# A change to a kernel

A Trainium2 kernel in raw Bass. Each change is traced through the code before it is run; then its result is given, and at the end why.

## The inputs

From the reference program:

~~~python
D_MODEL = 2048
BATCH = 1
SEQ = 256
DEPTH = 1
MIX_WIDTH = D_MODEL
DIFF_WIDTH = MIX_WIDTH // 2
SB_WIDTH = MIX_WIDTH - DIFF_WIDTH
DIFF_HEADS = 4
DIFF_QK_DIM = DIFF_WIDTH // (2 * DIFF_HEADS)
DIFF_V_DIM = 2 * DIFF_QK_DIM
SB_HEADS = 8
SB_HEAD_DIM = SB_WIDTH // SB_HEADS
D_FF = ((8 * D_MODEL // 3 + 255) // 256) * 256
ROPE_THETA = 500000.0
ROPE_DIM = DIFF_QK_DIM // 4
Q_BLOCK = 128
EPS = 1e-5
DIFF_QK_COLS = DIFF_HEADS * DIFF_QK_DIM
DIFF_V_COLS = DIFF_HEADS * DIFF_V_DIM
IN_COLS = 4 * DIFF_QK_COLS + DIFF_V_COLS + 3 * SB_WIDTH
kernel_name = "hybrid_diffattn_stickbreaking_macaron"
_drawn_inputs = setup_inputs
def setup_inputs(seed: int = 0) -> dict:
    key = jax.random.key(seed)
    ks = jax.random.split(key, 24)
    f32 = jnp.float32
    nrm = lambda k, shape, s: jax.random.normal(k, shape, f32) * s
    gain = lambda k, n: 1.0 + 0.01 * jax.random.normal(k, (DEPTH, n), f32)
    return {
        "x": jax.random.normal(ks[0], (BATCH, SEQ, D_MODEL), f32),
        "ffn1_norm": gain(ks[1], D_MODEL),
        "ffn1_w_gate": nrm(ks[2], (DEPTH, D_MODEL, D_FF), D_MODEL ** -0.5),
        "ffn1_w_up": nrm(ks[3], (DEPTH, D_MODEL, D_FF), D_MODEL ** -0.5),
        "ffn1_w_down": nrm(ks[4], (DEPTH, D_FF, D_MODEL), D_FF ** -0.5),
        "mix_norm": gain(ks[5], D_MODEL),
        "w_in": nrm(ks[6], (DEPTH, D_MODEL, IN_COLS), D_MODEL ** -0.5),
        "q_norm": gain(ks[7], DIFF_QK_DIM),
        "k_norm": gain(ks[8], DIFF_QK_DIM),
        "lambda_q1": nrm(ks[9], (DEPTH, DIFF_QK_DIM), 0.1),
        "lambda_k1": nrm(ks[10], (DEPTH, DIFF_QK_DIM), 0.1),
        "lambda_q2": nrm(ks[11], (DEPTH, DIFF_QK_DIM), 0.1),
        "lambda_k2": nrm(ks[12], (DEPTH, DIFF_QK_DIM), 0.1),
        "subln": gain(ks[13], DIFF_V_DIM),
        "w_out": nrm(ks[14], (DEPTH, MIX_WIDTH, D_MODEL), MIX_WIDTH ** -0.5),
        "ffn2_norm": gain(ks[15], D_MODEL),
        "ffn2_w_gate": nrm(ks[16], (DEPTH, D_MODEL, D_FF), D_MODEL ** -0.5),
        "ffn2_w_up": nrm(ks[17], (DEPTH, D_MODEL, D_FF), D_MODEL ** -0.5),
        "ffn2_w_down": nrm(ks[18], (DEPTH, D_FF, D_MODEL), D_FF ** -0.5),
        "final_norm": gain(ks[19], D_MODEL),
    }
def setup_inputs(seed=0):
    import zlib
    import numpy as np
    out = dict(_drawn_inputs(seed))
    spreads = {}
    factors = {'ffn1_norm': 8.0,
     'mix_norm': 5.838,
     'q_norm': 23.653,
     'k_norm': 23.969,
     'lambda_q1': 3.513,
     'subln': 64.0,
     'ffn2_norm': 44.51,
     'final_norm': 33.894,
     'lambda_q2': 6.841,
     'lambda_k2': 3.734}
    for name, (base, spread) in spreads.items():
        noise = np.random.default_rng([zlib.crc32(name.encode()), seed]).standard_normal(out[name].shape)
        drawn = base * np.exp(spread * noise) if base else spread * noise
        out[name] = __import__('jax').numpy.asarray(drawn.astype(out[name].dtype))
    for name, factor in factors.items():
        out[name] = (out[name] * factor).astype(out[name].dtype)
    return out
~~~

## The kernel

This version passes the check below. Parts that the changes do not touch are left out, as marked.

~~~python
from contextlib import ExitStack
import concourse.bass as bass
from concourse import mybir
F32 = mybir.dt.float32
F32R = mybir.dt.float32r
ALU = mybir.AluOpType
ACT = mybir.ActivationFunctionType
AX_X = mybir.AxisListType.X
P = 128
STRIP = 256
EPS = 1e-5
LAMBDA_INIT = 0.2
# ... lines 13 to 20 left out
NORM_MIX, NORM_FFN2, NORM_FINAL = 1, 2, 3
# ... lines 22 to 27 left out
def hybrid_layer(nc, x_t, params, consts, ffn1_gate, ffn1_up, ffn1_down, w_in, w_out,
                 ffn2_gate, ffn2_up, ffn2_down, out_t):
    D = w_out.shape[1]
    FF = ffn1_gate.shape[1]
    T = x_t.shape[2]
    KB = D // P
    NS = D // STRIP
# ... lines 35 to 44 left out
    def plan_ffn(gate, up, down, norm_in, norm_out):
        nonlocal s, g, r, part_at, moved_at
        for part, (f0, n) in enumerate(ff_parts):
# ... lines 48 to 58 left out
            else:
                common["last_moved"] = moved_at
                turns = last or (part == 1 and norm_out == NORM_FINAL)
# ... lines 62 to 73 left out
    for n, ph in enumerate(phases):
# ... lines 75 to 110 left out
    before = {}
    for n, step in enumerate(order):
        before[step] = {next(e for e in reversed(order[:n]) if b in banks_of(e))
                        for b in banks_of(step) if any(b in banks_of(e) for e in order[:n])}
    with ExitStack() as ctx:
        def sbuf(name, shape, dt=F32):
            return ctx.enter_context(nc.sbuf_tensor(name, [P, *shape], dt))
        def sem(name):
            return ctx.enter_context(nc.semaphore(name))
        x_res = sbuf("x_res", [NS, 2, T])
# ... lines 121 to 126 left out
        squares = sbuf("squares", [2, 2, T])
        square_sum = sbuf("square_sum", [2, T])
        mean_sq = sbuf("mean_sq", [4])
        diag = sbuf("diag", [2, P])
        rstd = sbuf("rstd", [T])
        rstd_tok = sbuf("rstd_tok", [2])
# ... lines 133 to 136 left out
        const = lambda name: const_sb[:, const_at[name][0]:const_at[name][1]]
# ... lines 138 to 154 left out
        normed = sbuf("normed", [2, 2, T])
        silu_out = normed[:, :, :, :].rearrange("p t a n -> p t (a n)")
        h_blocks = h_split[:, :, :, :, :].rearrange("p (i s) k h t -> p i (s k) h t", s=2)
        turned_32 = head_out[:, :, :, :].rearrange("p a b n -> p (a b n)").rearrange("p (q b t j) -> p q b t j", q=4, b=4, t=2)
        hidden_moved = lo_sum[:, :, :, :].rearrange("p a b n -> p (a b n)").rearrange("p (a b t j) -> p a b t j", a=4, b=4, t=2)
# ... lines 160 to 178 left out
        flat = lambda tile, lo: tile.rearrange("p a b -> p (a b)")[:, lo:lo + 1024].rearrange("p (t n) -> p t n", t=2)
        delta = [qk[:, 2 * i:2 * i + 2, :, :].rearrange("p h b n -> p h (b n)") for i in range(2)] + \
                [v[:, :, :, :].rearrange("p b h n -> p b (h n)"), flat(prob[:, 0:3, :], 0)]
# ... lines 182 to 188 stand in the diff
        x_landed = [sem(f"x_landed{n}") for n in range(NS)]
        params_landed = sem("params_landed")
        norm_consts_landed = sem("norm_consts_landed")
# ... lines 192 to 199 left out
        out_written = sem("out_written")
# ... lines 201 to 208 left out
        hidden_32 = sem("hidden_32")
        hidden_landed = sem("hidden_landed")
# ... lines 211 to 214 left out
        res_done = sem("res_done")
        first_squared = sem("first_squared")
        squared = sem("squared")
        x_hi_made = sem("x_hi_made")
        x_ready = sem("x_ready")
        squares_added = sem("squares_added")
# ... lines 221 to 224 left out
        norm_spread_done = sem("norm_spread_done")
        norm_ready = sem("norm_ready")
        prepared = sem("prepared")
        lam_ready = sem("lam_ready")
        last_block = sem("last_block")
# ... lines 230 to 235 stand in the diff
        v_ready = sem("v_ready")
        qk_squared = sem("qk_squared")
        rope_turned = sem("rope_turned")
# ... lines 239 to 330 left out
        def _(sp):
            moves = {}
            for ph in phases:
                source = weights_of(ph)
                def group_chunk(i, j):
                    c = 2 * ph["s0"] + 8 * i + j
                    sp.wait_ge(lo_made, 2 * c + 2 + 2 * (isinstance(c, int) and c == 6))
# ... lines 338 to 346 stand in the diff
                def group_chunks(i):
                    for j in range(8):
                        group_chunk(i, j)
                        at_first = isinstance(i, int) and i == 0
                        if j == 5 and not at_first:
                            move_turned(ph["moved"] + i)
                        if at_first:
                            for count in moves.pop(2 * ph["s0"] + j, ()):
                                move_turned(count)
                def wide_chunks(i):
                    for q in range(ph["chunks"]):
                        c = 2 * ph["s0"] + ph["chunks"] * i + q
                        sp.wait_ge(lo_made, 2 * c + 2)
# ... lines 360 to 366 stand in the diff
                    for j in range(4):
                        c = 2 * ph["s0"] + 4 * i + j
                        sp.wait_ge(lo_made, 2 * c + 2)
                        if ph["kind"] == "mix" and 2 * i < WIDE:
                            dst = w_raw[:, j, :].rearrange("p (k s n) -> p k s n", s=2, n=STRIP)
                            for h, done in enumerate((wide_landed[j], landed[j])):
                                sp.dma_start(dst[:, :, h, :], source(i, j)(h)).then_inc(done, 16)
# ... lines 374 to 377 left out
                        sp.dma_start(dst, source(i, j)).then_inc(landed[j], 16)
# ... lines 379 to 381 left out
                elif ph is phases[0]:
                    for k in range(4):
                        sp.dma_start(x_res[:, k // 2, k % 2, :], x_t[:, k, :]).then_inc((x_landed if k % 2 else x_block_landed)[k // 2], 16)
                        for w in range(2):
                            dst = w_raw[:, w, :].rearrange("p (k n) -> p k n", n=2 * STRIP)
                            sp.dma_start(dst[:, k:k + 1, :], source(0, 4 * w)[:, k:k + 1, :]).then_inc(
                                landed[w] if k == 3 else piece_landed[2 * k + w], 16)
                    for j in range(2, 8, 2):
                        for st in range(j, j + 2):
                            sp.dma_start(x_res[:, st, :, :], x_t[:, 2 * st:2 * st + 2, :]).then_inc(x_landed[st], 16)
                        for w in range(2):
                            group_chunk(0, j + w)
                        if j == 2:
                            sp.dma_start(const_sb[:, 0:FIRST_CONSTS], consts[:, 0:FIRST_CONSTS]).then_inc(norm_consts_landed, 16)
                    sp.dma_start(const_sb[:, FIRST_CONSTS:], consts[:, FIRST_CONSTS:]).then_inc(consts_landed, 16)
# ... lines 397 to 402 left out
                elif ph["kind"] == "wide":
                    for i in range(4):
                        wide_chunks(i)
                elif ph["kind"] == "residual":
                    loop(sp, ph["bodies"], four_chunks)
            for n, (lo, hi) in enumerate(OUT_PARTS):
# ... lines 409 to 415 stand in the diff
            def power(out, in_, done):
                nc.gpsimd.tensor_tensor(out, in_, const("minus_half").broadcast_to(out.shape), ALU.pow).then_inc(done, 1)
            def norm_rstd(n):
                pool.wait_ge(norm_mean, n + 1)
                power(rstd_tok[:, :], mean_sq[:, 0:2], norm_power)
# ... lines 421 to 430 left out
            out_power(0)
            for n in range(6, 8):
                qk_power(n)
# ... lines 434 to 439 stand in the diff
            nc.scalar.activation(warm[:, 1:2], nc.const_aps.tensor(1.0, (P, 1)), ACT.Copy)
            def hi_part(c, slot, kn, h):
                half = kn * STRIP // 2
                nc.scalar.activation(w_split[:, slot % 2, 0, h * half:(h + 1) * half],
                                     w_raw[:, slot, h * half:(h + 1) * half], ACT.Copy).then_inc(hi_made, 1)
# ... lines 445 to 452 left out
            def copy_lo(s, j, factor):
                bank = 2 * j
# ... lines 455 to 458 left out
            def x_hi_parts(strip, n):
                for b in range(2):
                    ins = nc.scalar.activation(x_split[:, strip, b, 0, :], x_res[:, strip, b, :], ACT.Copy,
                                               scale=gain_by_strip[:, n, strip, b:b + 1])
                ins.then_inc(x_hi_made, 1)
            def square_and_hi(q, strip, j, n, out=squares):
# ... lines 465 to 471 stand in the diff
                    for b in range(2):
                        ins = nc.scalar.activation(x_res[:, strip, b, :], x_res[:, strip, b, :], ACT.Copy,
                                                   scale=gain_by_strip[:, n, strip, b:b + 1])
                    ins.then_inc(x_hi_made, 1)
            gain_by_strip = param("gain").rearrange("p (n s b) -> p n s b", n=4, b=2)
            act.wait_ge(params_landed, 16)
            def first_squares_of(strips):
                for st in strips:
                    nc.scalar.activation(first_squares[st], x_res[:, st, :, :], ACT.Square).then_inc(first_squared, 1)
            for k in range(4):
                st, b = k // 2, k % 2
                act.wait_ge((x_landed if b else x_block_landed)[st], 16)
                nc.scalar.activation(x_split[:, st, b, 0, :], x_res[:, st, b, :], ACT.Copy,
                                     scale=gain_by_strip[:, 0, st, b:b + 1]).then_inc(x_hi_made if b else entry_x_hi, 1)
                for w in range(2):
                    act.wait_ge(landed[w] if k == 3 else piece_landed[2 * k + w], 16)
                    cols = slice(2 * STRIP * k, 2 * STRIP * (k + 1))
                    nc.scalar.activation(w_split[:, w, 0, cols], w_raw[:, w, cols], ACT.Copy).then_inc(
# ... lines 490 to 504 left out
            def turned_high(part, i):
                act.wait_ge(hidden_turned, part + 1)
                nc.scalar.activation(h_blocks[:, i, :, 0, :], psum[:, 6:8, :].rearrange("p s (k t) -> p (s k) t", k=2),
                                     ACT.Copy).then_inc(hidden_hi, 1)
            def moved_high(moved, i):
                act.wait_ge(hidden_landed, 256 * moved)
# ... lines 511 to 514 left out
            def ffn_in(ph):
                def body(i):
# ... lines 517 to 522 left out
                    for j in range(8):
# ... lines 524 to 533 left out
                        if j == (6 if zero else 3):
                            act.wait_ge(chunk_used, used_value(2 * s + j))
                            if at_first and ph["entry"]:
                                act.wait_ge(norm_power, ph["norm"] + 1)
                            if not zero:
                                act.wait_ge(hidden_done, g)
                            for t in range(2):
                                ins = nc.scalar.activation(silu_out[:, t, :], psum[:, t, :], ACT.Silu, scale=rstd_tok[:, t:t + 1])
                            ins.then_inc(silu_done, 1)
                loop(act, ph["bodies"], body, first=True, last=ph["kn"] != ph["next_kn"])
            def group_norm(ph, i):
# ... lines 545 to 550 stand in the diff
                        c = 2 * ph["s0"] + ph["chunks"] * i + q + 2
                        if i + q == 0 and ph["g0"] is None:
# ... lines 553 to 567 stand in the diff
                    act.wait_ge(last_squared, 2)
                    for b in range(2):
                        ins = nc.scalar.activation(x_res[:, NS - 1, b, :], x_res[:, NS - 1, b, :], ACT.Copy,
                                                   scale=gain_by_strip[:, n, NS - 1, b:b + 1])
                    ins.then_inc(x_hi_made, 1)
                def norm_part(strip, j):
                    act.wait_ge(res_done, ph["r0"] + strip + 1)
# ... lines 575 to 602 left out
            def sb_hi_parts(p):
                act.wait_ge(sb_values_done, p + 1)
                nc.scalar.activation(h_split[:, 4 + p, :, 0, :], psum[:, 4:6, 0:256], ACT.Copy).then_inc(sb_hi, 1)
            def mix(ph):
# ... lines 607 to 616 left out
                def evict_first(m):
                    s = ph["s0"] + m
                    bank = 2 * (m // 2 % 2)
# ... lines 620 to 633 left out
                def qk_gain(n):
                    act.wait_ge(qk_turned, n + 1)
                    kind = (n % 4) // 2
                    nc.scalar.activation(qk[:, n % 4, :, :], psum[:, qk_bank(n), :].rearrange("p (h t) -> p h t", h=2),
                                         ACT.Copy, scale=rest_gain[:, kind:kind + 1]).then_inc(qk_ready, 1)
# ... lines 639 to 660 left out
                def turn_copy(p):
                    act.wait_ge(turned, p + 1)
                    nc.scalar.activation(prob_t[:, :, :], psum[:, 4:6, 0:384], ACT.Copy).then_inc(turn_copied, 1)
# ... lines 664 to 677 left out
                def sb_logs(p):
# ... lines 679 to 682 left out
                    nc.scalar.activation(z, got, ACT.Copy, scale=SCALE).then_inc(sb_z, 1)
# ... lines 684 to 687 left out
                def sb_soft_high(p):
                    act.wait_ge(sb_soft, 2 * p + 2)
                    nc.scalar.activation(soft_split[:, 0, :, :], softplus, ACT.Copy).then_inc(sb_soft_hi, 1)
# ... lines 691 to 713 left out
                for m, (kind, n, _) in enumerate(mix_strips):
                    s = ph["s0"] + m
                    for half in range(2):
# ... lines 717 to 720 left out
                        elif half:
                            if kind == "sb_qk":
                                copy_lo(s, m % 2, 1.0)
                            else:
                                act.wait_ge(chunk_used, used_value(2 * s + 1))
                                act.wait_ge(psum_freed, freed_value(s - 1))
                                act.wait_ge(norm_power, NORM_MIX + 1)
                                for b in range(2):
                                    ins = nc.scalar.activation(lo_sum[:, m % 2, b, :], psum[:, 2 * (m % 2) + b, 256:512],
# ... lines 730 to 738 stand in the diff
                        for task, p in after[cc]:
                            task(p)
# ... lines 741 to 746 stand in the diff
        @block.vector
        def _(dve):
            dve.sem_inc(lo_made, LO_CREDIT)
# ... lines 750 to 759 left out
            def add_halves(s, j):
                bank = 2 * j
                dve.wait_ge(lo_copied, copied_value(s))
                nc.vector.tensor_tensor(strip_sum[:, j, :, :], psum[:, bank:bank + 2, 0:256], lo_sum[:, j, :, :],
                                        ALU.add).then_inc(psum_freed, 1)
                dve.wait_ge(psum_freed, freed_value(s))
            def x_lo_parts(q, strip, n):
                dve.wait_ge(x_hi_made, q + 1)
                for b in range(2):
                    ins = stt(x_split[:, strip, b, 1, :], x_res[:, strip, b, :], gain_by_strip[:, n, strip, b:b + 1],
                              x_split[:, strip, b, 0, :].bitcast(F32), ALU.mult, ALU.subtract)
# ... lines 771 to 782 stand in the diff
                dve.wait_ge(norm_done, n + 1)
                nc.vector.tensor_scalar(mean_sq[:, 0:2], psum[:, 4:6, 0], 1.0 / D, EPS, ALU.mult, ALU.add).then_inc(norm_mean, 1)
                if n != NORM_FINAL:
                    clear_sum()
            def norm_diagonal(n):
                dve.wait_ge(norm_power, n + 1)
                nc.vector.tensor_tensor(diag[:, :, :], const("ident").unsqueeze(1).broadcast_to([P, 2, P]),
                                        rstd_tok[:, :].unsqueeze(2).broadcast_to([P, 2, P]), ALU.mult).then_inc(norm_diag, 1)
            def eps_means():
                dve.wait_ge(norm_mean, NORM_MIX + 1)
                nc.vector.tensor_scalar(eps_mean[:, :, :], mean_sq[:, 0:2].unsqueeze(2).broadcast_to([P, 2, 2]), EPS, None,
                                        ALU.mult).then_inc(eps_ready, 1)
                dve.wait_ge(eps_ready, 1)
            def norm_copy(n):
                dve.wait_ge(norm_spread_done, 1)
                nc.vector.tensor_copy(rstd[:, :], psum[:, 6, 0:T]).then_inc(norm_ready, 1)
                dve.wait_ge(norm_ready, 1)
            dve.wait_ge(params_landed, 16)
            def add_first_squares(strips):
                for st in strips:
                    dve.wait_ge(first_squared, st + 1)
                    if st > 1:
                        dve.wait_ge(squares_added, st + 1)
                    nc.vector.tensor_tensor(square_sum[:, :, :], first_squares[0] if st == 1 else square_sum[:, :, :],
                                            first_squares[st], ALU.add).then_inc(squares_added, 3 if st == 1 else 1)
            for k in range(4):
                st, b = k // 2, k % 2
                dve.wait_ge(x_hi_made if b else entry_x_hi, st + 1)
                stt(x_split[:, st, b, 1, :], x_res[:, st, b, :], gain_by_strip[:, 0, st, b:b + 1],
                    x_split[:, st, b, 0, :].bitcast(F32), ALU.mult, ALU.subtract).then_inc(x_ready if b else entry_x_ready, 1)
# ... lines 813 to 828 left out
            nc.vector.tensor_tensor(lam_in[:, :], lam[:, :, 0], lam[:, :, 1], ALU.mult).then_inc(lam_ready, 1)
            nc.vector.tensor_scalar(subln_gain[:, :], param("subln"), 1.0 - LAMBDA_INIT, None, ALU.mult)
            def prepare():
# ... lines 832 to 840 left out
                for n, name in enumerate(("tri", "ones")):
                    nc.vector.tensor_copy(sum_weights[:, n, :], const(name)).then_inc(sum_weights_made, 1)
# ... lines 843 to 847 left out
            def finish_lambda():
# ... lines 849 to 851 left out
                nc.vector.tensor_scalar(neg_lam[:, :], lam_diff[:, :], -LAMBDA_INIT, None, ALU.add).then_inc(lam_ready, 1)
# ... lines 853 to 864 left out
            def turn_blocks(s):
# ... lines 866 to 869 left out
                ins.then_inc(hidden_32, 1)
            def ffn_in(ph):
                def body(i):
# ... lines 873 to 876 left out
                    for j in range(8):
# ... lines 878 to 901 left out
                        if j == 0 and at_first and ph["entry"] and ph["norm"]:
                            group_x_lo(ph["after"], 2)
                            group_x_lo(ph["after"], 3)
                        if j == 1 and at_first and ph["entry"] and ph["norm"]:
                            group_sums(ph["after"], 2)
                            group_sums(ph["after"], 3)
                        if j == 1 and at_first and ph["after"] is not None and ph["after"]["turns"] and ph["after"]["norm"] is None:
                            x_from_moved(ph["after"], 3)
                        if j == 2 and at_first and ph["entry"] and ph["norm"]:
# ... lines 911 to 916 stand in the diff
                    x_lo_parts(8 * ph["norm"] + 2 * i + j, 2 * i + j, ph["norm"])
# ... lines 918 to 923 stand in the diff
                nc.vector.tensor_tensor(strips, psum[:, 6:8, :].rearrange("p s (k t) -> p s k t", k=2), strips, ALU.add).then_inc(res_done, 1)
            def x_from_moved(ph, i):
                dve.wait_ge(hidden_landed, 256 * (ph["moved"] + i + 1))
                for t in range(2):
                    blocks = x_blocks[:, 4 * i:4 * i + 4, t * P:(t + 1) * P].rearrange("p b (a j) -> p b a j", a=4)
                    ins = nc.vector.tensor_tensor(blocks, hidden_moved[:, :, :, t, :].rearrange("p a b j -> p b a j"), blocks, ALU.add)
                ins.then_inc(res_done, 1)
            def wide(ph):
                for i in range(4):
                    bank = 2 * (i % 2)
                    sums = hidden_tok if ph["g0"] is None else delta[i]
                    by_move = ph["turns"] and (i < 3 or ph["norm"] is None)
                    for q in range(ph["chunks"]):
                        c = 2 * ph["s0"] + ph["chunks"] * i + q + 2
                        if q == ph["chunks"] - 1:
                            dve.wait_ge(chunk_used, used_value(c - 2))
                            for t in range(2):
# ... lines 941 to 945 left out
                                else:
                                    ins = stt(sums[:, t, :], got, ph["factor"], sums[:, t, :], ALU.mult, ALU.add)
                                ins.then_inc(*((psum_freed, freed_steps(ph)[i]) if t else (delta_made, 1)))
                        elif i + q == 0 and ph["g0"] is None:
                            sb_lo_parts(3)
                        elif i + q == 0 and not ph["all_moved"]:
                            turned_low(ph["groups"] - 1, ph["g0"] + ph["groups"] - 1)
                        if not (q == ph["chunks"] - 1 and by_move and ph["g0"] is None):
# ... lines 954 to 960 stand in the diff
                                dve.wait_ge(psum_freed, ph["s0"] + FREED_CREDIT + sum(freed_steps(ph)[:i + 1]))
                            for t in range(2):
                                from_ = (psum[:, bank + t, :] if ph["g0"] is None else sums[:, t, :])
                                ins = nc.vector.transpose(turned_32[:, :, :, t, :].rearrange("p q b j -> p b q j"),
                                                          from_.rearrange("p (b q j) -> p b q j", b=4, q=4))
                                if ph["g0"] is None and t == 1:
                                    ins.then_inc(psum_freed, freed_steps(ph)[i])
                            if ph["g0"] is None:
                                dve.wait_ge(psum_freed, ph["s0"] + FREED_CREDIT + sum(freed_steps(ph)[:i + 1]))
                                dve.sem_inc(hidden_32, 1)
# ... lines 971 to 977 stand in the diff
                n = ph["norm"]
                def body(i):
                    at_start = isinstance(i, int) and i == 0
                    at_end = isinstance(i, int) and i == ph["bodies"] - 1
                    for j in range(2):
# ... lines 983 to 992 left out
                        if n == NORM_FINAL and at_end and j:
                            for block, done in enumerate(((last_block, 1), (chunk_used, used_value(2 * s + 1)))):
                                dve.wait_ge(*done)
                                stt(x_res[:, strip, block, :], psum[:, 2 * j + block, 0:256], ph["factor"], x_res[:, strip, block, :],
                                    ALU.mult, ALU.add).then_inc(last_added, 1)
                            continue
                        dve.wait_ge(lo_copied, copied_last(s))
                        stt(x_res[:, strip, :, :], psum[:, 2 * j:2 * j + 2, 0:256], ph["factor"], x_res[:, strip, :, :],
                            ALU.mult, ALU.add).then_inc(psum_freed, 1)
# ... lines 1002 to 1004 left out
                        nc.vector.tensor_tensor(x_res[:, strip, :, :], x_res[:, strip, :, :], lo_sum[:, j, :, :],
                                                ALU.add).then_inc(res_done, 1)
# ... lines 1007 to 1013 left out
            def mix(ph):
# ... lines 1015 to 1017 left out
                def qk_rope(n):
# ... lines 1019 to 1025 left out
                    nc.vector.tensor_tensor(turned_sin[:, n % 2, :, :, 16:32], u[:, :, :, 0:16], table(1, 16, 32),
                                            ALU.mult).then_inc(qk_products, 1)
                def qk_means(n):
                    dve.wait_ge(qk_squared, n + 1)
                    stt(head_mean[:, n % 2, :].rearrange("p (b h) -> p b h", b=2),
                        head_sq[:, n % 2, :].rearrange("p (b h) -> p b h", b=2), 1.0 / P, eps_mean[:, :, :],
                        ALU.mult, ALU.add).then_inc(qk_mean_done, 1)
                    j = qk_strip[n] % 2
                    dve.wait_ge(qk_products, n + 1)
                    nc.vector.tensor_tensor(by_head(j)[:, :, :, 0:32], turned_cos[:, n % 2, :, :, :], turned_sin[:, n % 2, :, :, :],
                                            ALU.add).then_inc(qk_roped, 1)
                def qk_normalize(n):
# ... lines 1038 to 1042 left out
                    nc.vector.tensor_tensor(normed[:, n % 2, :, :].rearrange("p b (h d) -> p b h d", h=2), by_head(j),
                                            head_rstd[:, n % 2, :].rearrange("p (b h) -> p b h", b=2).unsqueeze(3).broadcast_to(
                                                [P, 2, 2, P]), ALU.mult).then_inc(qk_normed, 1)
                def masked(p):
                    dve.wait_ge(scores_done, p + 1)
                    mask = const("causal").unsqueeze(1).broadcast_to([P, 4, 384])
                    stt(prob[:, :, :], psum[:, 4:8, 0:384], SCALE, mask, ALU.mult, ALU.add).then_inc(scored, 1)
                def maxima(p):
# ... lines 1051 to 1057 left out
                    nc.vector.tensor_scalar(neg_max[:, :, :], seg_max[:, :, 0:2], -1.0, None, ALU.mult).then_inc(max_step, 1)
                def inverses(p):
# ... lines 1060 to 1065 left out
                    nc.vector.tensor_scalar(inv_sum[:, 2:4, :], inv_sum[:, 2:4, :], neg_lam[:, 0:1], None,
                                            ALU.mult).then_inc(weight_step, 1)
# ... lines 1068 to 1079 left out
                def out_normalize(p):
                    dve.wait_ge(out_power_done, p + 1)
                    nc.vector.tensor_tensor(head_out[:, :, :, :], psum[:, 6:8, :].rearrange("p h (b d) -> p h b d", b=2),
                                            out_rstd[:, :].rearrange("p (h b) -> p h b", h=2).unsqueeze(3).broadcast_to(
                                                [P, 2, 2, T]), ALU.mult).then_inc(out_normed, 1)
# ... lines 1085 to 1095 left out
                def sb_softplus(p):
                    dve.wait_ge(sb_log, 2 * p + 2)
                    stt(softplus, z, 0.0, softplus, ALU.max, ALU.add).then_inc(sb_soft, 1)
                    dve.wait_ge(sb_soft, 2 * p + 1)
                    nc.vector.tensor_tensor(diagonals(softplus), diagonals(softplus), on_diagonals("strict"),
                                            ALU.mult).then_inc(sb_soft, 1)
# ... lines 1102 to 1105 left out
                def sb_exponent(p):
# ... lines 1107 to 1109 left out
                    nc.vector.tensor_tensor(diagonals(sb_weight), diagonals(sb_weight), on_diagonals("strict_neg"),
                                            ALU.add).then_inc(sb_expo, 1)
# ... lines 1112 to 1138 left out
                def mix_scale(n, j):
                    nc.vector.tensor_tensor(qk[:, n % 2, :, :], strip_sum[:, j, :, :], both(rstd[:, :]),
                                            ALU.mult).then_inc(mix_scaled, 1)
                def evict_second(m):
                    s = ph["s0"] + m
                    bank = 2 * (m // 2 % 2)
# ... lines 1145 to 1156 left out
                for m, (kind, n, _) in enumerate(mix_strips):
                    s = ph["s0"] + m
                    j = m % 2
                    for half in range(2):
# ... lines 1161 to 1178 left out
                        for task, p in early[cc]:
                            task(p)
                        if cc == 3:
# ... lines 1182 to 1190 stand in the diff
                            group_sums(ph["after"], 3)
                        if cc == 4:
                            norm_copy(NORM_MIX)
# ... lines 1194 to 1202 left out
            dve.wait_ge(norm_spread_done, 2)
            dve.wait_ge(x_hi_made, 8 * NORM_FINAL + NS)
            for lo, hi in OUT_PARTS:
                nc.vector.tensor_tensor(x_blocks[:, lo:hi, :], x_blocks[:, lo:hi, :],
                                        psum[:, 6, 0:T].unsqueeze(1).broadcast_to([P, hi - lo, T]), ALU.mult).then_inc(out_ready, 1)
        @block.tensor
        def _(pe):
            pe.sem_inc(chunk_used, USED_CREDIT)
            mm = nc.tensor.matmul
# ... lines 1212 to 1263 left out
            def wait_banks(kind, n):
                for e in sorted(before[(kind, n)]):
                    pe.wait_ge(*bank_freed[e[0]](e[1]))
# ... lines 1267 to 1279 stand in the diff
                        for t in range(2):
                            ins = add(squares[:, 1, b, :], t, False, b == 1)
                ins.then_inc(norm_done, 1)
            def norm_spread(n):
                pe.wait_ge(norm_diag, 1)
                wait_banks("norm_spread", n)
                mm(psum[:, 6, 0:T], const("ones"), diag[:, :, :].rearrange("p b t -> p (b t)"),
                   start=True, stop=True).then_inc(norm_spread_done, 1)
# ... lines 1288 to 1303 left out
                        ins = nc.tensor.transpose(psum[:, 6 + k // 2, at:at + P], hidden_tok[:, b, k * P:(k + 1) * P], const("ident"))
                ins.then_inc(hidden_turned, 1)
            def x_turn(n):
                pe.wait_ge(psum_freed, freed_value((mix_s0 if n == 0 else phases[7]["s0"] + NS) - 1))
# ... lines 1308 to 1312 left out
                        ins = nc.tensor.transpose(psum[:, 6 + k // 2, at:at + P], source[:, b, k * P:(k + 1) * P], const("ident"))
                ins.then_inc(x_turned, 1)
            def wide_chunk(c, slot, bank, quarter, left=None, count=KB, waits=None, during=None, second_lo=1):
# ... lines 1316 to 1351 left out
            def ffn_in(ph):
                def body(i):
# ... lines 1354 to 1364 left out
                    for j in range(8):
                        if j == 4:
                            pe.wait_ge(psum_freed, s + 2)
                        waits = None if not entry or j > 3 else x_waits(ph["norm"])
# ... lines 1369 to 1501 left out
            def lambda_sums(_):
                pe.wait_ge(lam_ready, 1)
                wait_banks("lambda", 0)
                mm(psum[:, 4, 0:2], const("ones"), lam_in[:, :], start=True, stop=True).then_inc(lam_ones, 1)
# ... lines 1506 to 1529 left out
                if ph is phases[2]:
                    turn_rope()
            norm(NORM_FINAL)
            pe.wait_ge(norm_power, NORM_FINAL + 1)
            wait_banks("norm_spread", NORM_FINAL)
            for b in range(2):
                ins = mm(psum[:, 6, b * P:(b + 1) * P], rstd_tok[:, b:b + 1].broadcast_to([P, P]), const("ident"),
                         start=True, stop=True)
            ins.then_inc(norm_spread_done, 1)
def _constants():
    import numpy as np
    key, tok = np.arange(P), np.arange(256)
    c = {"ones": np.ones((P, P)), "ident": np.eye(P), "tri": key[:, None] >= key[None, :]}
    diag = np.where(key[:, None] >= key[None, :], 0.0, NEG)
    c["causal"] = np.concatenate([diag, np.zeros((P, P)), diag], axis=1)
    after = key[None, :] > key[:, None]
# ... lines 1546 to 1572 left out
    out = nc.dram_tensor("out_t", (P, blocks, tokens), F32, kind="ExternalOutput").ap()
# ... lines 1574 to 1577 left out
~~~

## The check

Each version is built for the chip and then run in the instruction-level simulator with its race detector on. The run must end, and the outputs must be finite and agree with the reference within bounds. A version can fail by a data race, a semaphore race, a deadlock, NaN or inf, wrong values, a read of memory that it has not written, or a refusal by the build. The simulator fills memory that was never written with NaN and refuses most reads of bytes that still belong to an earlier tile. The race detector takes semaphore waits and drains, with what follows from them, as order. Queue order serves between TensorE's matmuls and transposes, except in the row-tile case below; on another engine it does not order a compute instruction's write after an earlier compute instruction's read, whatever the distance. It also counts as data races, when nothing orders them, two engines on one PSUM bank and 32-partition quadrant, reads included; two matmuls from different row tiles of one tiling mode into one bank and quadrant; and two Pool instructions in which different Q7 cores both read or both write the same 16 partitions, the cores being counted from each operand's start partition. A wait on an engine's compute instruction covers its earlier compute instructions. Most reads of SBUF or PSUM bytes last written under another tensor's name are refused, padding included.

## Change 1, to the kernel above

~~~diff
--- before.py
+++ after.py
@@ -182,7 +182,8 @@
         first_squares = [qk[:, st, :, :] for st in range(4)] + [head_out[:, h, :, :] for h in range(2)] + \
                         [squares[:, h, :, :] for h in range(2)]
         psum = ctx.enter_context(nc.psum_tensor("psum", [P, 8, 512], F32))
-        OUT_PARTS = ((0, 1), (1, 3), (3, 6), (6, 9), (9, 12), (12, 14), (14, 16))
+        OUT_PARTS = ((3, 4), (4, 6), (6, 9), (9, 12), (12, 14), (14, 16))
+        POOL_PART = (0, 3)
         x_blocks = x_res[:, :, :, :].rearrange("p s k t -> p (s k) t")
         landed = [sem(f"chunk_landed{n}") for n in range(RAW_SLOTS)]
         wide_landed = [sem(f"wide_landed{n}") for n in range(RAW_SLOTS)]
@@ -230,6 +231,7 @@
         last_added = sem("last_added")
         last_squared = sem("last_squared")
         out_ready = sem("out_ready")
+        pool_scaled = sem("pool_scaled")
         lam_ones = sem("lam_ones")
         lam_exped = sem("lam_exped")
         mix_scaled = sem("mix_scaled")
@@ -338,9 +340,9 @@
                     dst = w_raw[:, j % 4, :].rearrange("p (k n) -> p k n", n=2 * STRIP)
                     side_by_side = ph is phases[0] and isinstance(i, int) and i == 0
                     sp.dma_start(dst, source(i, j // 2 + 4 * (j % 2) if side_by_side else j)).then_inc(landed[j % 4], 16)
-                def move_turned(count):
+                def move_turned(count, quarters=4):
                     sp.wait_ge(hidden_32, count)
-                    for q in range(4):
+                    for q in range(quarters):
                         for a in range(4):
                             sp.dma_start(hidden_moved[32 * q:32 * q + 32, a, :, :, :], turned_32[32 * a:32 * a + 32, q, :, :, :]).then_inc(
                                 hidden_landed, 16)
@@ -360,7 +362,7 @@
                         dst = w_raw[:, c % 4, :].rearrange("p (k n) -> p k n", n=2 * STRIP)
                         sp.dma_start(dst, source(i, q)).then_inc(landed[c % 4], 16)
                         for count in moves.pop(c, ()):
-                            move_turned(count)
+                            move_turned(count, 3 if ph["g0"] is not None and ph["all_moved"] and count == ph["last_moved"] else 4)
                     if ph["turns"] and (i < 3 or ph["norm"] is None):
                         moves.setdefault(2 * ph["s0"] + ph["chunks"] * (i + 1) + 4, []).append(ph["moved"] + i + 1)
                 def four_chunks(i):
@@ -409,7 +411,7 @@
                 if n % 2 == 0:
                     sp.wait_ge(out_ready, n + 1)
                     sp.dma_start(out_t[:, lo:hi, :], x_blocks[:, lo:hi, :]).then_inc(out_written, 16)
-            sp.wait_ge(out_written, 16 * len(OUT_PARTS))
+            sp.wait_ge(out_written, 16 * (len(OUT_PARTS) + 1))
         @block.gpsimd
         def _(pool):
             pool.wait_ge(norm_consts_landed, 16)
@@ -434,6 +436,11 @@
             out_power(1)
             norm_rstd(NORM_FFN2)
             norm_rstd(NORM_FINAL)
+            pool.wait_ge(x_hi_made, 8 * NORM_FINAL + NS)
+            pool.wait_ge(norm_ready, 2)
+            lo, hi = POOL_PART
+            nc.gpsimd.tensor_tensor(x_blocks[:, lo:hi, :], x_blocks[:, lo:hi, :],
+                                    rstd[:, :].unsqueeze(1).broadcast_to([P, hi - lo, T]), ALU.mult).then_inc(pool_scaled, 1)
         @block.scalar
         def _(act):
             act.dma_start(param_sb[:, :], params).then_inc(params_landed, 16)
@@ -465,7 +472,7 @@
                 if n != NORM_FINAL:
                     x_hi_parts(strip, n)
                 if q >= 2 and out is squares:
-                    act.wait_ge(squares_added, q + n)
+                    act.wait_ge(squares_added, q + 2 * n)
                 nc.scalar.activation(out[:, j, :, :], x_res[:, strip, :, :], ACT.Square).then_inc(squared, 1)
                 if n == NORM_FINAL:
                     act.wait_ge(squared, squared_value(q))
@@ -545,6 +552,21 @@
                 act.wait_ge(res_done, ph["r0"] + i + 1)
                 for j in range(2):
                     square_and_hi(8 * ph["norm"] + 2 * i + j, 2 * i + j, j, ph["norm"], normed if i == 3 else squares)
+            def group_high(ph, i):
+                act.wait_ge(res_done, ph["r0"] + i + 1)
+                for j in range(2):
+                    x_hi_parts(2 * i + j, ph["norm"])
+            def group_squares(ph, i):
+                n = ph["norm"]
+                for j in range(2):
+                    if i < 3:
+                        act.wait_ge(squares_added, 8 * n + 2 * i + j + 2 * n)
+                    nc.scalar.activation((normed if i == 3 else squares)[:, j, :, :], x_res[:, 2 * i + j, :, :],
+                                         ACT.Square).then_inc(squared, 1)
+            def move_last_quarter(count):
+                act.wait_ge(hidden_32, count)
+                for a in range(4):
+                    act.dma_start(hidden_moved[96:128, a, :, :, :], turned_32[32 * a:32 * a + 32, 3, :, :, :]).then_inc(hidden_landed, 16)
             def wide(ph):
                 for i in range(4):
                     for q in range(ph["chunks"]):
@@ -553,15 +575,19 @@
                             sb_hi_parts(3)
                         elif i + q == 0 and not ph["all_moved"]:
                             turned_high(ph["part"], ph["groups"] - 1)
+                        elif i + q == 0:
+                            move_last_quarter(ph["last_moved"])
                         hi_parts(c, c // 4, c % 4, ph["kn"])
                         if i == 0 and q == 1 and ph["g0"] is not None and ph["all_moved"]:
                             moved_high(ph["last_moved"], ph["groups"] - 1)
-                        if q == 2 and i and ph["norm"] is not None:
+                        if ph["norm"] is not None and ph["chunks"] == 4 and q == 2 and i:
                             group_norm(ph, i - 1)
+                        if ph["norm"] is not None and ph["chunks"] == 3 and q == 0 and i > 1:
+                            group_norm(ph, i - 2)
             def residual(ph):
                 n = ph["norm"]
                 def last_strip():
-                    act.wait_ge(squares_added, 8 * n + NS - 1 + n)
+                    act.wait_ge(squares_added, 8 * n + NS - 1 + 2 * n)
                     for b in range(2):
                         act.wait_ge(last_added, b + 1)
                         nc.scalar.activation(squares[:, 1, b, :], x_res[:, NS - 1, b, :], ACT.Square).then_inc(last_squared, 1)
@@ -730,9 +756,13 @@
                                                                ACT.Copy, scale=rstd_tok[:, b:b + 1])
                                 ins.then_inc(lo_copied, 1)
                         c = 2 * ph["s0"] + cc + 2
+                        if cc == 0:
+                            group_high(ph["after"], 2)
                         hi_parts(c, c // 4, c % 4, HALF_K)
                         if cc == 0:
-                            group_norm(ph["after"], 3)
+                            group_high(ph["after"], 3)
+                            group_squares(ph["after"], 2)
+                            group_squares(ph["after"], 3)
                         if cc % 4 == 3 and kind == "diff_qk":
                             qk_square(qk_strip.index(m - 1))
                             qk_square(qk_strip.index(m))
@@ -741,6 +771,12 @@
             for ph in phases:
                 {"ffn_in": ffn_in, "wide": wide, "residual": residual, "mix": mix}[ph["kind"]](ph)
             for n, (lo, hi) in enumerate(OUT_PARTS):
+                if n == 0:
+                    act.wait_ge(norm_spread_done, 2)
+                    nc.scalar.activation(rstd[:, :], psum[:, 6, 0:T], ACT.Copy).then_inc(norm_ready, 1)
+                if n == 5:
+                    act.wait_ge(pool_scaled, 1)
+                    act.dma_start(out_t[:, slice(*POOL_PART), :], x_blocks[:, slice(*POOL_PART), :]).then_inc(out_written, 16)
                 if n % 2 == 1:
                     act.wait_ge(out_ready, n + 1)
                     act.dma_start(out_t[:, lo:hi, :], x_blocks[:, lo:hi, :]).then_inc(out_written, 16)
@@ -771,12 +807,15 @@
                 ins.then_inc(x_ready, 1)
             def add_squares(q, source, n):
                 dve.wait_ge(squared, squared_value(q))
-                dve.wait_ge(squares_added, q + n + 1)
+                dve.wait_ge(squares_added, q + 2 * n + 1)
                 nc.vector.tensor_tensor(square_sum[:, :, :], square_sum[:, :, :], source, ALU.add).then_inc(squares_added, 1)
             def x_lo_and_sum(q, strip, j, n):
                 if n != NORM_FINAL:
                     x_lo_parts(q, strip, n)
                 add_squares(q, squares[:, j, :, :], n)
+            def fold_sum(n):
+                dve.wait_ge(squares_added, 10 * n + 9)
+                nc.vector.tensor_tensor(square_sum[:, 0, :], square_sum[:, 0, :], square_sum[:, 1, :], ALU.add).then_inc(squares_added, 1)
             def clear_sum():
                 nc.vector.memset(square_sum[:, :, :], 0.0).then_inc(squares_added, 1)
             def norm_means(n):
@@ -911,6 +950,7 @@
                             norm_means(ph["norm"])
                         if ph is phases[0] and at_first and j == 4:
                             add_first_squares(range(4, NS))
+                            fold_sum(0)
                 loop(dve, ph["bodies"], body, first=True, last=True)
             def group_x_lo(ph, i):
                 for j in range(2):
@@ -918,6 +958,8 @@
             def group_sums(ph, i):
                 for j in range(2):
                     add_squares(8 * ph["norm"] + 2 * i + j, (normed if i == 3 else squares)[:, j, :, :], ph["norm"])
+                if i == 3:
+                    fold_sum(ph["norm"])
             def x_from_turn(ph):
                 dve.wait_ge(x_turned, 1 if ph["norm"] == NORM_MIX else 2)
                 strips = x_res[:, NS - 2:NS, :, :]
@@ -954,7 +996,7 @@
                             lo_parts(c, c % 4, ph["kn"])
                         if i == 0 and q == 1 and ph["g0"] is not None and ph["all_moved"]:
                             moved_low(ph["groups"] - 1, ph["g0"] + ph["groups"] - 1)
-                        if q == 1 and i and ph["turns"]:
+                        if i and ph["turns"] and q == (ph["chunks"] - 1 if ph["chunks"] == 3 else 1):
                             x_from_moved(ph, i - 1)
                         if q == ph["chunks"] - 1 and by_move:
                             if ph["g0"] is not None:
@@ -971,7 +1013,7 @@
                                 lo_parts(c, c % 4, ph["kn"])
                             else:
                                 ins.then_inc(hidden_32, 1)
-                        if q == 0 and i > 1 and ph["norm"] is not None:
+                        if q == (1 if ph["chunks"] == 3 else 0) and i > 1 and ph["norm"] is not None:
                             group_x_lo(ph, i - 2)
                             group_sums(ph, i - 2)
             def residual(ph):
@@ -1182,9 +1224,9 @@
                             eps_means()
                         if cc == 0:
                             x_from_turn(ph["after"])
+                            group_x_lo(ph["after"], 2)
                         lo_parts(c, c % 4, HALF_K)
                         if cc == 0:
-                            group_x_lo(ph["after"], 2)
                             group_x_lo(ph["after"], 3)
                         if cc == 1:
                             group_sums(ph["after"], 2)
@@ -1267,13 +1309,14 @@
             def norm(n):
                 if n == 0:
                     pe.wait_ge(norm_consts_landed, 16)
-                pe.wait_ge(squares_added, 9 * n + (8 if n == NORM_FINAL else 9))
+                pe.wait_ge(squares_added, 10 * n + (8 if n == NORM_FINAL else 10))
                 wait_banks("norm", n)
                 def add(sq, t, start, stop):
                     return mm(psum[:, 4 + t, 0:1], sq[:, t * P:(t + 1) * P], const("ones")[:, 0:1], start=start, stop=stop)
+                parts = 2 if n == NORM_FINAL else 1
                 for t in range(2):
-                    for b in range(2):
-                        ins = add(square_sum[:, b, :], t, b == 0, n != NORM_FINAL and b == 1)
+                    for b in range(parts):
+                        ins = add(square_sum[:, b, :], t, b == 0, n != NORM_FINAL)
                 if n == NORM_FINAL:
                     for b in range(2):
                         pe.wait_ge(last_squared, b + 1)
~~~

### Trace

1. Hunks in order.
- `OUT_PARTS` shrinks to six parts over blocks 3..16; `POOL_PART = (0, 3)`.
- New semaphore `pool_scaled`.
- `move_turned` takes `quarters`; in an `all_moved` wide phase the move whose count is `last_moved` issues 3 of 4 on SP.
- Final `out_written` target becomes 16*(6+1) = 112.
- Pool gains a multiply of `x_blocks[0:3]` by `rstd`.
- ACT: `squares_added` waits use 2*n; `group_high`, `group_squares`, `move_last_quarter` are new; group order in the 3-chunk wide phase and in mix changes.
- ACT tail: PSUM bank 6 is copied to `rstd`, with `norm_ready` +1; a DMA sends the Pool part.
- DVE: `fold_sum`, new counts, `x_from_moved` at q = 2 and groups at q = 1 for 3 chunks; `group_x_lo(2)` goes before `lo_parts` in mix.
- PE: `norm` waits 10*n + 10 (or 8) and reads one folded half for n below 3.

2. Are the `squares_added` counts right? First squares: st 1 gives 3, st 2..7 give 6 more, total 9. `fold_sum(0)` waits 9 and makes 10; `norm(0)` waits 10; the clear makes 11. For n=1, q=8 waits 8+2+1 = 11. Eight adds give 19, the fold waits 19 and makes 20, `norm(1)` waits 20, the clear makes 21. For n=2, q=16 waits 21; the adds reach 29, the fold 30, the clear 31. For n=3, q=24 waits 31; seven adds reach 38, which is 10*3+8. `last_strip` waits 24+7+6 = 37, the value after q=29, the last user of `squares[:, 1]`. ACT at q=10 waits 12, the value after q=8 was added. All counts agree.

3. Do the PE flags suit one half? `start=b == 0`, with `stop=n != NORM_FINAL`: for n below 3 a single matmul opens and closes the group; for the final norm two matmuls stay open for the `last_squared` terms. The fold is in place, with equal start partitions, behind its count wait. The sum is the same.

4. Three-chunk wide phase, by hand. DVE i=0: q=2 transposes group 0. i=1: q=2 runs `x_from_moved(0)`, which waits `hidden_landed`, and only then transposes over `turned_32`. The next SP move waits `hidden_32` from that transpose, so `hidden_moved` is free by then. i=2: q=2 gives group 1; i=3: q=2 gives group 2. ACT runs `group_norm(0)` at i=2, q=0, and `group_norm(1)` at i=3, q=0; both `res_done` values come from earlier DVE work. DVE adds group 0 at i=2, q=1 and group 1 at i=3, q=1, after ACT's q=0. No cycle shows.

5. `x_from_moved(2)` now follows the `psum_freed` increment of i=3, and `hidden_moved` shares bytes with `lo_sum`. Could ACT write `lo_sum` too early in mix? At cc 0 ACT runs `group_high(ph["after"], 2)`, which waits `res_done` r0+3, the increment on that very add; `copy_lo` at half 1 comes later. What runs before it at half 0 is left out.

6. Mix cc 0 for deadlock. ACT: `group_high(2)`, `hi_parts`, `group_high(3)` (needs `x_from_turn`), then squares 2 (needs 14 and 15, made by group 1) and 3. DVE: `x_from_turn`, `group_x_lo(2)`, `lo_parts`, `group_x_lo(3)`, then the sums at cc 1. Each side's need stands ahead of it on the other, and the order of `x_hi_made` stays 13, 14, 15, 16.

7. Last quarter. SP issues 12 DMAs and ACT 4, still 16*16 = 256 on `hidden_landed`. Both wait for the same `hidden_32` count. ACT's DMA stands at i+q = 0, ahead of its `moved_high` at q=1. Where the SP move key is set and where `turn_blocks` is called are left out; on the printed lines the two halves match, as kind, `g0` and `all_moved` select the same phase. Partitions 96:128 and q=3 are the missing quarter.

8. Output coverage. Blocks 0..3 come from Pool, 3..16 from DVE. ACT handles n = 1, 3, 5 and waits `pool_scaled` before its extra DMA; seven DMAs give 112. The Pool operands are all SBUF, which suits the rule that GpSimd cannot touch PSUM. `norm_ready` is 1 after `norm_copy` and 2 after the ACT copy, so Pool's wait for 2 means that copy. Pool and DVE write disjoint blocks.

9. Who reads bank 6 at the end? PE writes `psum[:, 6, ...]` and increments `norm_spread_done` to 2. ACT now does `act.wait_ge(norm_spread_done, 2)` and then `nc.scalar.activation(rstd[:, :], psum[:, 6, 0:T], ACT.Copy)`. DVE does `dve.wait_ge(norm_spread_done, 2)`, `dve.wait_ge(x_hi_made, 8 * NORM_FINAL + NS)`, and multiplies with `psum[:, 6, 0:T]` as an input, six times. Does anything order the two? `x_hi_made` reaches 32 on ACT's last gain copy in the residual phase, before the `rstd` copy; it does not cover that copy. The copy increments only `norm_ready`, which Pool awaits and DVE does not. In the other direction ACT's first wait on `out_ready` is at n == 1, after the copy issued at n == 0. No edge exists either way.

10. Both accesses cover 128 partitions, thus all four quadrants of bank 6. The Trainium skill's PSUM page states that two engines on one bank and quadrant collide, ScalarE read against VectorE read included, and that colliding readers get wrong data. The check counts this as a data race. Both start on the same semaphore value, so they also meet in time.

11. Other tail accesses: the old readers of `rstd` lie in mix, far behind the chain through the final norm. Pool reads `rstd` behind `norm_ready` 2. Nothing else fails there.

12. Ranking: the only fault found is the unordered pair of bank 6 reads, ACT's `rstd` copy against DVE's output scaling, present on every schedule. The counts, the fold and the regrouping hold as far as printed. The forecast is a data race of the PSUM bank kind at the kernel's end.

Verdict before the run: it fails with a data race (chance of passing: 4 in 100).

### Result

The version failed with a data race.

~~~text
PsumBankConflict: PSUM bank conflict (core 0): DVE READ(psum) and the earlier Activation READ(psum) both use PSUM bank 6, partitions 0-31, and nothing orders them: the earlier instruction is Activation instruction #1009 and engine DVE is only synchronized with Activation instructions through #1008.
Prior Instruction I-3356 : ACT Activation wait:S[norm_spread_done]>=2 out=[dt.float32@rstd_set:[[256, 128], [1, 256]]] in=[dt.float32@psum_set+3072:[[4096, 128], [1, 256]], 0, 1, 0] func=ActivationFunctionType.Copy  update:S[norm_ready]++1
Current Instruction I-5892 : DVE TensorTensor wait:S[x_hi_made]>=32 out=[dt.float32@x_res_set+768:[[4096, 128], [1, 256]]] in=[dt.float32@x_res_set+768:[[4096, 128], [1, 256]], dt.float32@psum_set+3072:[[4096, 128], [1, 256]]] op=AluOpType.mult  update:S[out_ready]++1
~~~

## Trying a fix

Step 9 found this fault: `psum_set+3072` is bank 6 (6*512), `x_res_set+768` is the first part, (3, 4), and `x_hi_made` at 32 covers ACT through #1008, one short of the `rstd` copy. DVE must wait for that copy, which `norm_ready` 2 marks.

~~~diff
--- before.py
+++ after.py
@@ -1243,5 +1243,5 @@
                     copy_rope()
             norm_means(NORM_FINAL)
-            dve.wait_ge(norm_spread_done, 2)
+            dve.wait_ge(norm_ready, 2)
             dve.wait_ge(x_hi_made, 8 * NORM_FINAL + NS)
             for lo, hi in OUT_PARTS:
~~~

`norm_ready` reaches 2 only with ACT's copy, itself behind `norm_spread_done` 2, so one wait orders all six DVE reads after both PE's write and ACT's read. ACT needs `out_ready` only later, at n == 1, so no cycle arises. The printed lines raise `norm_ready` exactly twice. What remains is a fault hidden in the output tail: Pool's blocks are disjoint, and seven DMAs give 112, so that risk looks small. Chance of passing: 92 in 100.

The patched version passed the check.

The pass confirms that ordering DVE's reads after ACT's copy removes the conflict; the patched version was not run on a chip. The patch cures the fault: the order it adds is what two readers of one bank need. It takes back no part of the change. No run tested the fold, regrouping or split move alone.

## Why change 1 failed

The rule that decides the case is that two engines on one PSUM bank and quadrant need an order, reads included. It comes from the check's text and the Trainium skill's PSUM page, which measured ScalarE read against VectorE read as a collision error with wrong data, so overlapping reads would harm a chip run (not run). Before the change DVE was the only printed reader of that bank in this tail.

The trace in hindsight. The forecast was right, and by the true cause. Step 9 decided it: it showed that `x_hi_made` 32 precedes the `rstd` copy and that the copy's count, `norm_ready` 2, is awaited by Pool and not by DVE. Its words that DVE does not await `norm_ready` are too broad: `norm_copy` waits for count 1, which does not cover ACT's copy. Step 10 supplied the rule for two reads.

The recounts in step 2 (11, 20, 21, 30, 31, 38, 37), 256 in step 7 and 112 in step 8 hold. Steps 5 and 7 rested partly on left-out lines, as they said. The patched version keeps the regrouping, fold and split move unchanged and passes, which settles those doubts for the simulator.

To carry over. When a change adds an access, read or write, to a PSUM bank and quadrant that another engine also uses, look for an order between the two accesses themselves, in either direction. A shared wait on the producer leaves the two readers unordered, and ScalarE and VectorE reads of one bank and quadrant collide when they overlap in time.
